# Hybrid layer: NSA, RWKV and MoBA heads, then gated convolutional feed-forward

A Trainium2 kernel in Tile, and a series of changes to it. Each change is traced through the code, then its result is given.

The kernel computes one layer over 512 tokens of width 1024, splitting matrix operands into high and low float32r parts for `mm3`. After the norm, a `while` loop interleaves projections from `fill` with two `rw_pair` generators, which advance by `N0` and `N1` segments a round, `rw_pair(1)` starting after a lag. Attention heads, the output projection and the feed-forward follow; `ab` and later `ab2` accumulate the two halves of the down projection over `NJ` = 22 steps. Many SBUF tiles share the tags `q`, `rk`, `t8` and `x`, and PSUM tiles the tags in `PB`. Tile supplies the semaphores, and a tile waits at its first write until its tag has a free slot.

## The inputs

The reference program's inputs, by name, type and shape:

~~~text
x: float32 [1, 512, 1024]
attn_norm: float32 [1, 1024]
w_in: float32 [1, 1024, 3218]
nsa_cmp_pos: float32 [1, 2, 32, 64]
nsa_cmp_w1: float32 [1, 2, 2048, 256]
nsa_cmp_w2: float32 [1, 2, 256, 64]
nsa_out_gain: float32 [1, 384]
rw_mu: float32 [1, 896]
rw_w0: float32 [1, 256]
rw_w2: float32 [1, 32, 256]
rw_a0: float32 [1, 256]
rw_a2: float32 [1, 32, 256]
rw_g2: float32 [1, 64, 256]
rw_k_k: float32 [1, 256]
rw_k_a: float32 [1, 256]
rw_r_k: float32 [1, 4, 64]
rw_lnx_w: float32 [1, 256]
rw_lnx_b: float32 [1, 256]
moba_out_gain: float32 [1, 384]
w_out: float32 [1, 1024, 1024]
ffn_norm: float32 [1, 1024]
ffn_w_in: float32 [1, 1024, 5632]
ffn_conv_w: float32 [1, 3, 2816]
ffn_conv_b: float32 [1, 2816]
ffn_w_out: float32 [1, 2816, 1024]
final_norm: float32 [1024]
~~~

## The kernel

This version passes the check below.

~~~python
from contextlib import ExitStack
import numpy as np
import concourse.bass as bass
import concourse.tile as tile
from concourse import mybir
from concourse._compat import with_exitstack
import concourse._compat as _compat
def _quiet(msg, *args, **kwargs):
    pass
_compat.warn_once_per_call_stack = _quiet
_compat.log.warn_once_per_call_stack = _quiet
try:
    bass.log.warn_once_per_call_stack = _quiet
except Exception:
    pass
MARKS = []
N0, N1, LAG = 4, 3, 1
F32 = mybir.dt.float32
F32R = mybir.dt.float32r
AF = mybir.ActivationFunctionType
OP = mybir.AluOpType
AX = mybir.AxisListType
S, D, KT, NT = 512, 1024, 8, 4
FF, NJ = 2816, 22
CH, NCH = 64, 8
NCMP = 31
BIGF = 1e30
EPS = 1e-6
LN_EPS = 64e-5
DECAY = 0.606531
COLS = {}
_n = 0
for _name, _w in (("attn_norm", 8), ("ffn_norm", 8), ("mu", 7), ("w0", 2), ("a0", 2), ("k_k", 2),
                  ("k_a", 2), ("r_k", 2), ("lnx_w", 2), ("lnx_b", 2), ("nsa_gain", 3),
                  ("moba_gain", 3), ("conv_w", 66), ("conv_b", 22), ("pos", 64), ("w2", 256)):
    COLS[_name] = (_n, _w)
    _n += _w
NCOLS = _n
CST = {}
_n = 0
for _name, _w in (("ident", 128), ("cmask", 512), ("armask", 128), ("offmask", 64), ("i64", 64),
                  ("bones", 128), ("cadd", 128), ("cmul", 128)):
    CST[_name] = (_n, _w)
    _n += _w
NCST = _n
T_R, T_K, T_V, T_LORA, T_KC, T_VC, T_Q, T_KS, T_KW, T_MQ, T_MK, T_MV = 0, 2, 4, 6, 7, 8, 9, 12, 13, 14, 17, 20
Q_BUFS, R_BUFS = 23, 22
def b3(ap, n):
    return ap[:, :, None].to_broadcast([ap.shape[0], ap.shape[1], n])
@with_exitstack
def hybrid_layer(ctx: ExitStack, tc: tile.TileContext, xT, cst, cols, lora, fgain, wA, wVn, cw1,
                 wO, wF, wG, out, dbg=None):
    nc = tc.nc
    act, dve, pool, pe, sp = nc.scalar, nc.vector, nc.gpsimd, nc.tensor, nc.sync
    sb = ctx.enter_context(tc.tile_pool(name="sb", bufs=1))
    ps = ctx.enter_context(tc.tile_pool(name="ps", bufs=1, space=bass.MemoryType.PSUM))
    dr = ctx.enter_context(tc.tile_pool(name="dr", bufs=2, space=bass.MemoryType.DRAM))
    def mark(label):
        MARKS.append((label, nc.cur_bb.bb.instructions[-1].name))
    def dump(name, ap):
        if dbg and name in dbg:
            sp.dma_start(dbg[name], ap)
    PB = {"mm": 2, "s": 3, "pt": 2, "ot": 1}
    def bank(tag, name=None):
        return ps.tile([128, 512], F32, name=name or tag, tag="b_" + tag, bufs=PB[tag])
    def q2(name, shape=(128, 512), dt=F32):
        return sb.tile(list(shape), dt, name=name, tag="q", bufs=Q_BUFS)
    def r2(name, shape=(128, 512), dt=F32):
        return sb.tile(list(shape), dt, name=name, tag="rk", bufs=R_BUFS)
    def xt(name, dt=F32R):
        return sb.tile([128, 512], dt, name=name, tag="x", bufs=16)
    xtn = xt
    def t8(name, shape, dt=F32):
        return sb.tile(list(shape), dt, name=name, tag="t8", bufs=4)
    def sm(name, n, tag="sm", bufs=12):
        return sb.tile([128, n], F32, name=name, tag=tag, bufs=bufs)
    xr = [r2(f"xr{k}") for k in range(KT)]
    colt = sb.tile([128, NCOLS], F32, name="colt")
    first = [T_LORA, T_R, T_K, T_V]
    fraw = [t8("fraw", (128, 1024)) for _ in first]
    def load_x(k):
        sp.dma_start(xr[k], xT[k * 128:(k + 1) * 128, :])
    load_x(0)
    sp.dma_start(colt, cols)
    sp.dma_start(fraw[0], wA[first[0]])
    for i in range(1, 4):
        load_x(2 * i - 1)
        sp.dma_start(fraw[i], wA[first[i]])
        load_x(2 * i)
    load_x(7)
    def col(name, i=0):
        o = COLS[name][0] + i
        return colt[:, o:o + 1]
    cstt = sb.tile([128, NCST], F32, name="cstt")
    lorat = sb.tile([128, 256], F32, name="lorat")
    def con(name):
        o, w = CST[name]
        return cstt[:, o:o + w]
    ident = con("ident")
    ones = sb.tile([128, 1], F32, name="ones")
    pool.memset(ones, 1.0)
    mhalf = sb.tile([128, 8], F32, name="mhalf")
    pool.memset(mhalf, -0.5)
    scanm = sb.tile([128, 512], F32, name="scanm")
    pool.memset(scanm, 1.0)
    pool.memset(scanm[:, 0:512:64], 0.0)
    omka = sb.tile([128, 2], F32, name="omka")
    rcol = sb.tile([128, 4], F32, name="rcol")
    wcnt = [0]
    def wunit(raw, w, dve_lo=True):
        hi = sb.tile([128, 512], F32R, name="whi", tag="whi", bufs=4)
        lo = sb.tile([128, 512], F32R, name="wlo", tag="wlo", bufs=4)
        act.copy(hi[:, :w], raw)
        wcnt[0] += 1
        (dve if dve_lo else pool).tensor_tensor(lo[:, :w], raw, hi[:, :w].bitcast(F32), op=OP.subtract)
        return hi, lo
    def wload(src, w=1024):
        raw = sb.tile([128, 1024], F32, name="wraw", tag="wraw", bufs=2)
        sp.dma_start(raw[:, :w], src)
        return raw
    def wtiles(src, n=8):
        raw = wload(src, n * 128)
        got = []
        for u in range(0, n, 4):
            m = min(4, n - u)
            hi, lo = wunit(raw[:, u * 128:(u + m) * 128], m * 128)
            for i in range(m):
                got.append((hi[:, i * 128:(i + 1) * 128], lo[:, i * 128:(i + 1) * 128]))
        return got
    def mm3(o, a, b, first, last):
        (ah, al), (bh, bl) = a, b
        pe.matmul(o, ah, bh, start=first, stop=False)
        pe.matmul(o, ah, bl, start=False, stop=False)
        pe.matmul(o, al, bh, start=False, stop=last)
    mark('norm')
    xh, xl = [], []
    acc = r2("acc")
    fw = [[] for _ in first]
    def first_unit(i, u):
        raw = fraw[i][:, u * 512:(u + 1) * 512]
        hi, lo = q2("fwh", dt=F32R), q2("fwl", dt=F32R)
        act.copy(hi, raw)
        (pool if u else dve).tensor_tensor(lo, raw, hi.bitcast(F32), op=OP.subtract)
        fw[i] += [(hi[:, j * 128:(j + 1) * 128], lo[:, j * 128:(j + 1) * 128]) for j in range(4)]
    for k in range(KT):
        h, l = xt("xh"), xt("xl")
        act.activation(h, xr[k], AF.Identity, scale=col("attn_norm", k))
        dve.scalar_tensor_tensor(l, xr[k], col("attn_norm", k), h.bitcast(F32), op0=OP.mult, op1=OP.subtract)
        xh.append(h)
        xl.append(l)
        if k % 2 == 0:
            first_unit(k // 2, 0)
        else:
            first_unit(k // 2, 1)
        if k == 0:
            act.activation(acc, xr[k], AF.Square)
        else:
            sq = r2("sq")
            if k % 2:
                pool.tensor_tensor(sq, xr[k], xr[k], op=OP.mult)
            else:
                act.activation(sq, xr[k], AF.Square)
            dve.tensor_tensor(acc, acc, sq, op=OP.add)
    def rstd_tokens(acc_t, rc, tag):
        p = bank(tag, "rs")
        for t in range(NT):
            pe.matmul(p[:, t:t + 1], acc_t[:, t * 128:(t + 1) * 128], ones, start=True, stop=True)
        ms = sm("ms", 4)
        dve.tensor_scalar(ms, p[:, 0:4], 1.0 / D, EPS, op0=OP.mult, op1=OP.add)
        pool.tensor_tensor(rc, ms, mhalf[:, 0:4], op=OP.pow)
        pb = bank(tag, "rb")
        for t in range(NT):
            pe.matmul(pb[:, t * 128:(t + 1) * 128], rc[:, t:t + 1].to_broadcast([128, 128]), ident,
                      start=True, stop=True)
        rb = sb.tile([128, 512], F32, name="rstdb", tag="rstdb", bufs=1)
        act.copy(rb, pb)
        return rb
    def proj_fm(i):
        p = bank("mm")
        w = wtiles(wA[i])
        for k in range(KT):
            mm3(p, w[k], (xh[k], xl[k]), k == 0, k == KT - 1)
        return p
    rstd_box = [None]
    def consts_late():
        sp.dma_start(cstt, cst)
        sp.dma_start(lorat, lora)
        dve.tensor_scalar(omka, colt[:, COLS["k_a"][0]:COLS["k_a"][0] + 2], -1.0, 1.0, op0=OP.mult, op1=OP.add)
    def rw_in(i, p=None):
        mark(f'rwproj{i}')
        if p is None:
            p = proj_fm(i)
        ex = r2("ex", (128, 513))
        pool.memset(ex[:, 0:1], 0.0)
        dve.tensor_tensor(ex[:, 1:513], p, rstd_box[0], op=OP.mult)
        d = r2("d")
        pool.tensor_tensor(d, ex[:, 0:512], ex[:, 1:513], op=OP.subtract)
        o = r2("rwin")
        dve.scalar_tensor_tensor(o, d, col("mu", i), ex[:, 1:513], op0=OP.mult, op1=OP.add)
        return o
    def rw_pair(p, r, k, v, L):
        ch = lambda t: t.rearrange("p (c t) -> p c t", c=NCH)
        rbank = lambda: bank("pt" if p == 0 else "s", "rw")
        mark(f'rwpre{p}')
        cs0 = p * 128
        pw, pa = rbank(), rbank()
        pe.matmul(pw, lorat[0:32, cs0:cs0 + 128], L[0:32], start=True, stop=True)
        sg = r2("sg")
        act.activation(sg, pw, AF.Sigmoid, bias=col("w0", p))
        pe.matmul(pa, lorat[32:64, cs0:cs0 + 128], L[32:64], start=True, stop=True)
        a = r2("a")
        act.activation(a, pa, AF.Sigmoid, bias=col("a0", p))
        pg = rbank()
        pe.matmul(pg, lorat[64:128, cs0:cs0 + 128], L[64:128], start=True, stop=True)
        g = r2("g")
        act.copy(g, pg)
        yield
        cs = r2("cs")
        dve.tensor_tensor_scan(cs, scanm, sg, 0.0, op0=OP.mult, op1=OP.add)
        E = r2("E", (128, NCH, CH + 1))
        pool.memset(E[:, :, 0:1], 1.0)
        act.activation(E[:, :, 1:CH + 1], ch(cs), AF.Exp, scale=-DECAY)
        Ei = r2("Ei")
        act.activation(Ei, cs, AF.Exp, scale=DECAY)
        yield
        sq = r2("ksq")
        act.activation(sq, k, AF.Square, scale=col("k_k", p))
        pss = rbank()
        for t in range(NT):
            pe.matmul(pss[:, 2 * t:2 * t + 2], sq[:, t * 128:(t + 1) * 128], con("bones")[:, 0:128:64],
                      start=True, stop=True)
        rn = sm("rn", 8)
        dve.tensor_scalar(rn, pss[:, 0:8], 1e-24, None, op0=OP.max)
        rn2 = sm("rn2", 8)
        pool.tensor_tensor(rn2, rn, mhalf, op=OP.pow)
        prn = rbank()
        for t in range(NT):
            rb = sb.tile([128, 2, 64], F32, name="rnb", tag="rnb", bufs=2)
            dve.tensor_copy(rb, b3(rn2[:, 2 * t:2 * t + 2], 64))
            pe.matmul(prn[:, t * 128:(t + 1) * 128], rb.rearrange("p a b -> p (a b)"), ident, start=True, stop=True)
        yield
        kkn = r2("kkn")
        dve.scalar_tensor_tensor(kkn, k, col("k_k", p), prn, op0=OP.mult, op1=OP.mult)
        t1 = r2("t1")
        dve.tensor_scalar(t1, a, col("k_a", p), omka[:, p:p + 1], op0=OP.mult, op1=OP.add)
        k2 = r2("k2")
        pool.tensor_tensor(k2, k, t1, op=OP.mult)
        yield
        big = t8("abk", (128, 4, 512))
        AR = big[:, 0:2, :]
        bb, kb = big[:, 2, :], big[:, 3, :]
        dve.scalar_tensor_tensor(ch(AR[:, 0, :]), ch(kkn), -1.0, E[:, :, 0:CH], op0=OP.mult, op1=OP.mult)
        dve.tensor_tensor(ch(AR[:, 1, :]), ch(r), E[:, :, 1:CH + 1], op=OP.mult)
        yield
        t2 = r2("t2")
        pool.tensor_tensor(t2, kkn, a, op=OP.mult)
        dve.tensor_tensor(bb, t2, Ei, op=OP.mult)
        dve.tensor_tensor(kb, k2, Ei, op=OP.mult)
        eC = sm("eC", 8)
        dve.tensor_copy(eC, E[:, :, CH])
        yield
        rb_ = r2("rb_")
        dve.scalar_tensor_tensor(rb_, r, col("r_k", p), k2, op0=OP.mult, op1=OP.mult)
        pbn = rbank()
        pe.matmul(pbn, con("bones"), rb_, start=True, stop=True)
        bv = r2("bv")
        dve.tensor_tensor(bv, pbn, v, op=OP.mult)
        R64 = ((0, 64), (64, 128))
        TS = lambda t: t.rearrange("p (c h x) -> p c h x", c=4, h=2)
        mark(f'rwG{p}')
        G = t8("G", (128, 4, 2, 2, 2, CH))
        for c0 in (0, 2):
            pbs = rbank(), rbank()
            for cc in (c0, c0 + 1):
                for j, src in ((0, bb), (1, kb)):
                    o = ((cc - c0) * 2 + j) * 128
                    for par, cp in ((0, 0), (1, 1), (0, 1), (1, 0)):
                        (r0, r1), (q0, q1) = R64[par], R64[cp]
                        c = 2 * cc + cp
                        pe.matmul(pbs[par][q0:q1, o:o + 128], src[r0:r1, c * 64:(c + 1) * 64],
                                  AR[r0:r1, :, c * 64:(c + 1) * 64], start=True, stop=True)
            yield
            for par in range(2):
                for k_ in range(2):
                    dve.tensor_tensor(G[:, c0 + k_, par].rearrange("p j a t -> p j (a t)"),
                                      pbs[par][:, k_ * 256:(k_ + 1) * 256].rearrange("p (j n) -> p j n", j=2),
                                      con("armask")[:, None, :].to_broadcast([128, 2, 128]), op=OP.mult)
        yield
        R = r2("R")
        for cc in range(4):
            pool.tensor_tensor(TS(R)[:, cc], G[:, cc, :, 0, 0, :], con("offmask")[:, None, :].to_broadcast([128, 2, CH]), op=OP.mult)
        mark(f'rwsub{p}')
        s1 = dr.tile([128, 4, 2, CH], F32, name="s1")
        sp.dma_start(s1, G[:, :, :, 0, 0, :])
        NB = sb.tile([64, 16, 16], F32, name="NB", tag="NB", bufs=1)
        for i in range(8):
            par, b = divmod(i, 4)
            r0 = par * 64 + 16 * b
            sp.dma_start(NB[i * 8:(i + 1) * 8], s1[r0:r0 + 16, :, :, 16 * b:16 * b + 16].rearrange("i c h j -> (c h) i j"))
        yield
        X = sb.tile([64, 16, 16], F32, name="X", tag="X", bufs=1)
        pool.memset(X, 0.0)
        pool.memset(X.rearrange("p i j -> p (i j)")[:, 0:256:17], 1.0)
        for kk in range(15, 0, -1):
            w = 16 - kk
            tmp = sb.tile([64, 16, 16], F32, name="stmp", tag="stmp", bufs=1)
            dve.tensor_tensor(tmp[:, 0:kk, 0:w], NB[:, 0:kk, kk:kk + 1].to_broadcast([64, kk, w]),
                              X[:, kk:kk + 1, kk:16].to_broadcast([64, kk, w]), op=OP.mult)
            dve.tensor_tensor(X[:, 0:kk, kk:16], X[:, 0:kk, kk:16], tmp[:, 0:kk, 0:w], op=OP.add)
        yield
        XX = sb.tile([64, 16, 16], F32, name="XX", tag="XX", bufs=1)
        dve.tensor_copy(XX, X.rearrange("p i j -> p j i"))
        yield
        Dv, DvT = r2("Dv"), r2("DvT")
        pool.memset(Dv, 0.0)
        pool.memset(DvT, 0.0)
        for src, dst in ((XX, DvT), (X, Dv)):
            s2 = dr.tile([64, 16, 16], F32, name="s2")
            sp.dma_start(s2, src)
            for i in range(8):
                par, b = divmod(i, 4)
                r0 = par * 64 + 16 * b
                sp.dma_start(ch(dst)[r0:r0 + 16, :, 16 * b:16 * b + 16],
                             s2[i * 8:(i + 1) * 8].rearrange("c i j -> i c j"))
        def tok(src):
            pb = rbank()
            for cc in range(4):
                pe.transpose(pb[:, cc * 128:(cc + 1) * 128], src[:, cc * 128:(cc + 1) * 128], ident)
            return pb
        def tt_(lhs, rhs, n=64):
            outs = []
            per = 512 // (2 * n)
            for c0 in range(0, 4, per):
                pb = rbank()
                for cc in range(c0, c0 + per):
                    for par in range(2):
                        o = ((cc - c0) * 2 + par) * n
                        for q0, q1 in R64:
                            pe.matmul(pb[q0:q1, o:o + n], lhs(cc, par)[q0:q1], rhs(cc, par)[q0:q1], start=True, stop=True)
                outs.append(pb)
            return outs
        mark(f'rwtok{p}')
        TM = t8("TM", (128, 4, 512))
        TA = TM[:, 0:2, :].rearrange("p a n -> p (a n)").rearrange("p (c h a t) -> p c h a t", c=4, h=2, a=2)
        MU = TM[:, 2:4, :].rearrange("p a n -> p (a n)").rearrange("p (c h a t) -> p c h a t", c=4, h=2, a=2)
        TAv, MUv = (z.rearrange("p c h a t -> p (c h) a t") for z in (TA, MU))
        act.copy(TAv[:, :, 0, :], ch(tok(AR[:, 0, :])))
        yield
        bt, kt, vt = r2("bt"), r2("kt"), r2("vt")
        act.copy(bt, tok(bb))
        yield
        act.copy(kt, tok(kb))
        act.copy(vt, tok(v))
        bt, kt, vt = TS(bt), TS(kt), TS(vt)
        yield
        pb, = tt_(lambda cc, h: G[:, cc, h, 1, 0, :], lambda cc, h: vt[:, cc, h, :])
        act.copy(TAv[:, :, 1, :], ch(pb))
        mark(f'rwinv{p}')
        yield
        QT = r2("QT")
        pb, = tt_(lambda cc, h: TS(R)[:, cc, h, :], lambda cc, h: TS(DvT)[:, cc, h, :])
        act.copy(QT, pb)
        Y = Dv
        for it in range(3):
            yield
            Yn = r2("Y")
            pb, = tt_(lambda cc, h: TS(QT)[:, cc, h, :], lambda cc, h: TS(Y)[:, cc, h, :])
            dve.tensor_tensor(Yn, pb, Dv, op=OP.add)
            Y = Yn
        yield
        for i, pb in enumerate(tt_(lambda cc, h: TS(Y)[:, cc, h, :], lambda cc, h: TA[:, cc, h], n=128)):
            act.copy(MU[:, 2 * i:2 * i + 2].rearrange("p c h a t -> p (c h a t)"), pb)
        mark(f'rwZ{p}')
        yield
        ZT, W0, rT = r2("ZT"), r2("W0"), r2("rT")
        CP = lambda t, cp: t.rearrange("p (c q x) -> p c q x", c=4, q=2)[:, :, cp, :]
        def tf_(terms):
            pbs = rbank(), rbank()
            for cc in range(4):
                for cp, par in ((0, 0), (1, 1), (0, 1), (1, 0)):
                    (r0, r1), (q0, q1) = R64[cp], R64[par]
                    for i, (lhs, rhs) in enumerate(terms):
                        pe.matmul(pbs[cp][q0:q1, cc * 64:(cc + 1) * 64], lhs(cc, par)[r0:r1], rhs(cc, par)[r0:r1],
                                  start=i == 0, stop=i == len(terms) - 1)
            return [pb[:, 0:256].rearrange("p (c x) -> p c x", c=4) for pb in pbs]
        for cp, pb in enumerate(tf_([(lambda cc, h: MU[:, cc, h, 0, :], lambda cc, h: bt[:, cc, h, :])])):
            dve.tensor_tensor(CP(ZT, cp), pb, con("i64")[:, None, :].to_broadcast([128, 4, CH]), op=OP.add)
        for cp, pb in enumerate(tf_([(lambda cc, h: bt[:, cc, h, :], lambda cc, h: MU[:, cc, h, 1, :]),
                                     (lambda cc, h: kt[:, cc, h, :], lambda cc, h: vt[:, cc, h, :])])):
            dve.tensor_tensor(CP(W0, cp), pb, b3(eC[:, cp:8:2], CH), op=OP.mult)
        for cp, pb in enumerate(tf_([(lambda cc, h: MU[:, cc, h, 0, :], lambda cc, h: G[:, cc, h, 0, 1, :])])):
            dve.tensor_tensor(CP(rT, cp), pb, CP(AR[:, 1, :], cp), op=OP.add)
        mark(f'rwchain{p}')
        yield
        St = [None, ch(W0)[:, 0, :]]
        Sall = r2("Sall")
        for c in range(1, NCH - 1):
            yield
            pb = rbank()
            for r0, r1 in R64:
                pe.matmul(pb[r0:r1, 0:64], ch(ZT)[r0:r1, c, :], St[c][r0:r1], start=True, stop=True)
            sn = ch(Sall)[:, c, :]
            dve.scalar_tensor_tensor(sn, pb[:, 0:64], eC[:, c:c + 1], ch(W0)[:, c, :], op0=OP.mult, op1=OP.add)
            St.append(sn)
        mark(f'rwO{p}')
        yield
        po = rbank()
        for cc in range(4):
            for par in range(2):
                o = (cc * 2 + par) * 64
                for j, rhs in ((0, MU[:, cc, par, 1, :]), (1, vt[:, cc, par, :])):
                    for q0, q1 in R64:
                        pe.matmul(po[q0:q1, o:o + 64], G[q0:q1, cc, par, j, 1, :], rhs[q0:q1], start=j == 0, stop=j == 1)
        O = r2("O")
        act.copy(O, po)
        yield
        pbs = rbank(), rbank()
        for cc in range(4):
            for par, cp in ((0, 0), (1, 1), (0, 1), (1, 0)):
                c = 2 * cc + cp
                if c:
                    (r0, r1), (q0, q1) = R64[par], R64[cp]
                    pe.matmul(pbs[par][q0:q1, cc * 64:(cc + 1) * 64], ch(rT)[r0:r1, c, :], St[c][r0:r1], start=True, stop=True)
        for par in range(2):
            pb = pbs[par][:, 0:256].rearrange("p (c x) -> p c x", c=4)
            Ov = TS(O)[:, :, par, :]
            dve.tensor_tensor(Ov[64:128, 0:1], Ov[64:128, 0:1], pb[64:128, 0:1], op=OP.add)
            dve.tensor_tensor(Ov[:, 1:4], Ov[:, 1:4], pb[:, 1:4], op=OP.add)
        yield
        mean, var, rs = sm("mean", 8), sm("var", 8), sm("rs", 8)
        dve.tensor_reduce(mean, ch(O), axis=AX.X, op=OP.add)
        dve.tensor_scalar(mean, mean, 1.0 / 64, None, op0=OP.mult)
        yield
        cen = r2("cen")
        dve.tensor_tensor(ch(cen), ch(O), b3(mean, CH), op=OP.subtract)
        csq = r2("csq")
        act.activation(csq, cen, AF.Square)
        yield
        dve.tensor_reduce(var, ch(csq), axis=AX.X, op=OP.add)
        dve.tensor_scalar(var, var, 1.0 / 64, LN_EPS, op0=OP.mult, op1=OP.add)
        pool.tensor_tensor(rs, var, mhalf, op=OP.pow)
        yield
        on = r2("on")
        dve.tensor_tensor(ch(on), ch(cen), b3(rs, CH), op=OP.mult)
        pt_ = tok(on)
        yield
        y = r2("y")
        act.activation(y, pt_, AF.Identity, scale=col("lnx_w", p), bias=col("lnx_b", p))
        pool.tensor_tensor(y, y, bv, op=OP.add)
        o = r2("o")
        dve.tensor_tensor(o, y, g, op=OP.mult)
        oh, ol = r2("oh", dt=F32R), r2("ol", dt=F32R)
        act.copy(oh, o)
        dve.tensor_tensor(ol, o, oh.bitcast(F32), op=OP.subtract)
        oT[3 + p] = oh, ol
    def evac_q(p):
        P = q2("P")
        dve.scalar_tensor_tensor(P, p, -0.125, rstd_box[0], op0=OP.mult, op1=OP.mult)
        res = []
        for lo, hi in ((0, 64), (64, 128)):
            t = q2("qt", dt=F32R)
            act.copy(t[lo:hi], P[lo:hi])
            dve.tensor_tensor(t[64 - lo:128 - lo], P[lo:hi], t[lo:hi].bitcast(F32), op=OP.subtract)
            res.append(t)
        return res
    def evac_k(p):
        P = q2("P")
        dve.tensor_tensor(P, p, rstd_box[0], op=OP.mult)
        kl = q2("kl", dt=F32R)
        res = []
        for lo, hi in ((0, 64), (64, 128)):
            t = q2("kk", dt=F32R)
            act.copy(t[lo:hi], P[lo:hi])
            act.copy(t[64 - lo:128 - lo], P[lo:hi])
            dve.tensor_tensor(kl[lo:hi], P[lo:hi], t[lo:hi].bitcast(F32), op=OP.subtract)
            res.append((t, kl, lo))
        return res
    def proj_v(w_ap, width, nh, gates=None):
        wt = []
        for u in range(4):
            raw = wload(w_ap[:, 2 * u * width:2 * (u + 1) * width], 2 * width)
            for i in range(2):
                hi = q2("vwh", (128, width), F32R)
                lo = q2("vwl", (128, width), F32R)
                r_ = raw[:, i * width:(i + 1) * width]
                act.copy(hi, r_)
                dve.tensor_tensor(lo, r_, hi.bitcast(F32), op=OP.subtract)
                wt.append((hi, lo))
        vv = [q2("vv", (128, NT, 2, 64), F32R) for _ in range(nh)]
        for t in range(NT):
            p = bank("mm")
            for k in range(KT):
                a = (xh[k][:, t * 128:(t + 1) * 128], xl[k][:, t * 128:(t + 1) * 128])
                mm3(p[:, 0:width], a, wt[k], k == 0, k == KT - 1)
            if gates is not None:
                act.activation(gates[:, t, :], p[:, nh * 64:nh * 64 + 18], AF.Sigmoid, scale=rcol[:, t:t + 1])
            for h in range(nh):
                src = p[:, h * 64:(h + 1) * 64]
                act.activation(vv[h][:, t, 0, :], src, AF.Identity, scale=rcol[:, t:t + 1])
                dve.scalar_tensor_tensor(vv[h][:, t, 1, :], src, rcol[:, t:t + 1], vv[h][:, t, 0, :].bitcast(F32),
                                         op0=OP.mult, op1=OP.subtract)
        return vv
    def proj_vt(i):
        p = proj_fm(i)
        P = q2("P")
        dve.tensor_tensor(P, p, rstd_box[0], op=OP.mult)
        pt_ = bank("mm")
        for t in range(NT):
            pe.transpose(pt_[:, t * 128:(t + 1) * 128], P[:, t * 128:(t + 1) * 128], ident)
        src = pt_.rearrange("p (t h d) -> p t h d", t=NT, h=2)
        vv = []
        for h in range(2):
            v = q2("vv", (128, NT, 2, 64), F32R)
            act.copy(v[:, :, 0, :], src[:, :, h, :])
            dve.tensor_tensor(v[:, :, 1, :], src[:, :, h, :], v[:, :, 0, :].bitcast(F32), op=OP.subtract)
            vv.append(v)
        return vv
    def head(qt, kk, vv, OP_, par, sums):
        kh, kl, lo = kk
        hi = lo + 64
        pth = t8("pth", (128, 13, 128), F32R)
        ptl = t8("ptl", (128, 13, 128), F32R)
        for i in range(NT):
            n = (i + 1) * 128
            s_ = bank("s")
            qs = slice(i * 128, (i + 1) * 128)
            pe.matmul(s_[:, 0:n], qt[:, qs], kh[:, 0:n], start=True, stop=False)
            pe.matmul(s_[:, 0:n], qt[lo:hi, qs], kl[lo:hi, 0:n], start=False, stop=True)
            P = sb.tile([128, 512], F32, name="prob", tag="prob", bufs=3)
            m = sm("m", 1)
            dve.tensor_tensor_reduce(out=P[:, 0:n], in0=s_[:, 0:n], in1=con("cmask")[:, 512 - n:512], scale=1.0,
                                     scalar=3e38, op0=OP.add, op1=OP.min, accum_out=m)
            act.activation(P[:, 0:n], P[:, 0:n], AF.Exp, bias=m, scale=-1.0, accum_out=sums[:, i, par:par + 1])
            t_ = bank("pt")
            for b in range(i + 1):
                pe.transpose(t_[:, b * 128:(b + 1) * 128], P[:, b * 128:(b + 1) * 128], ident)
            src = t_[:, 0:n].rearrange("p (b q) -> p b q", q=128)
            act.copy(pth[:, i:i + 3 * i + 1:3, :], src)
            dve.tensor_tensor(ptl[:, i:i + 3 * i + 1:3, :], src, pth[:, i:i + 3 * i + 1:3, :].bitcast(F32), op=OP.subtract)
        o = bank("ot")
        for b in range(NT):
            w = vv[:, b].rearrange("p a d -> p (a d)")
            for j, t in ((0, pth), (1, ptl)):
                pe.matmul(o[:, b * 128:512], w, t[:, 4 * b:3 * b + 4, :], start=b == 0 and j == 0,
                          stop=b == NT - 1 and j == 1)
        tmp = r2("otmp")
        act.copy(tmp[0:64], o[64:128])
        dve.tensor_tensor(OP_[par * 64:par * 64 + 64, :], o[0:64], tmp[0:64], op=OP.add)
    def pair_tokens(OPt, tag="ot"):
        o = bank(tag)
        for t in range(NT):
            pe.transpose(o[:, t * 128:(t + 1) * 128], OPt[:, t * 128:(t + 1) * 128], ident)
        return o
    def finish_pair(src, gain_col, r=None):
        sq = r2("sqo")
        act.activation(sq, src, AF.Square)
        ss, c0 = sm("ss", 8), sm("c0", 8)
        dve.tensor_reduce(ss, sq.rearrange("p (h d) -> p h d", d=64), axis=AX.X, op=OP.add)
        if r is not None:
            dve.tensor_tensor(ss, ss, r, op=OP.mult)
            dve.tensor_tensor(ss, ss, r, op=OP.mult)
        dve.tensor_scalar(ss, ss, 1.0 / 64, EPS, op0=OP.mult, op1=OP.add)
        pool.tensor_tensor(c0, ss, mhalf, op=OP.pow)
        if r is not None:
            dve.tensor_tensor(c0, c0, r, op=OP.mult)
        on = r2("ono")
        dve.tensor_tensor(on.rearrange("p (h d) -> p h d", d=64), src.rearrange("p (h d) -> p h d", d=64),
                          b3(c0, 64), op=OP.mult)
        pt_ = pair_tokens(on, "ot")
        oh, ol = (r2 if r is None else xtn)("oh", dt=F32R), (r2 if r is None else xtn)("ol", dt=F32R)
        act.activation(oh, pt_, AF.Identity, scale=gain_col)
        dve.scalar_tensor_tensor(ol, pt_, gain_col, oh.bitcast(F32), op0=OP.mult, op1=OP.subtract)
        return oh, ol
    def compress(i_tile, kv):
        p = proj_fm(i_tile)
        P = q2("cP")
        dve.tensor_tensor(P, p, rstd_box[0], op=OP.mult)
        o0 = COLS["pos"][0] + kv * 32
        bhl = []
        for half in range(2):
            blk = q2("blk", (128, 8, 2, 32))
            pool.memset(blk[:, :, :, NCMP:32], 0.0)
            for g in range(2):
                lo, hi = g * 64, g * 64 + 64
                v = P[lo:hi, 16 * half:16 * half + 496].rearrange("p (n a) -> p a n", a=16)
                for par in range(2):
                    pos = colt[lo:hi, o0 + par * 16 + half * 8:o0 + par * 16 + half * 8 + 8]
                    dve.tensor_tensor(blk[par * 64:par * 64 + 64, :, g, 0:NCMP], v[:, par:16:2, :], b3(pos, NCMP), op=OP.add)
            f = blk.rearrange("p a g n -> p a (g n)")
            for u in range(2):
                h = q2("bhl", (128, 4, 128), F32R)
                act.copy(h[:, :, 0:64], f[:, 4 * u:4 * u + 4])
                dve.tensor_tensor(h[:, :, 64:128], f[:, 4 * u:4 * u + 4], h[:, :, 0:64].bitcast(F32), op=OP.subtract)
                bhl.append(h)
        ph = bank("ot")
        for u in range(4):
            raw = wload(cw1[kv, :, u * 1024:(u + 1) * 1024])
            for v in range(2):
                hi, lo = wunit(raw[:, v * 512:(v + 1) * 512], 512)
                for i in range(2):
                    tp = u * 4 + v * 2 + i
                    pe.matmul(ph[:, 0:256], bhl[tp // 4][:, tp % 4, :], hi[:, i * 256:(i + 1) * 256], start=tp == 0, stop=False)
                    pe.matmul(ph[:, 0:256], bhl[tp // 4][:, tp % 4, :], lo[:, i * 256:(i + 1) * 256], start=False, stop=tp == 15)
        hl, hd, hg = q2("hl", (64, 256)), q2("hd", (64, 256)), q2("hg", (64, 256))
        act.copy(hl, ph[64:128, 0:256])
        dve.tensor_tensor(hd, ph[0:64, 0:256], hl, op=OP.add)
        dve.tensor_tensor(hg, hd, hd, op=OP.mult)
        dve.tensor_scalar(hg, hg, 0.044715, 1.0, op0=OP.mult, op1=OP.add)
        dve.tensor_tensor(hg, hg, hd, op=OP.mult)
        act.activation(hg, hg, AF.Tanh, scale=0.7978845608028654)
        dve.scalar_tensor_tensor(hd, hg, 1.0, hd, op0=OP.add, op1=OP.mult)
        pt_ = bank("ot")
        for t in range(2):
            pe.transpose(pt_[:, t * 64:(t + 1) * 64], hd[:, t * 128:(t + 1) * 128], ident[0:64, 0:64])
        hT = q2("hT", (128, 2, 64))
        act.mul(hT.rearrange("p a n -> p (a n)"), pt_[:, 0:128], 0.5)
        return hT
    def w2c(kv, t):
        o = COLS["w2"][0] + kv * 128 + t * 64
        return colt[:, o:o + 64]
    KC = sb.tile([128, 2, 2, 32], F32R, name="KC")
    Vbd = [sb.tile([64, 128], F32, name=f"Vbd{j}") for j in range(3)]
    def compress_k():
        hT = compress(T_KC, 0)
        p = bank("ot")
        for t in range(2):
            pe.matmul(p[0:64, 0:64], w2c(0, t), hT[:, t, :], start=t == 0, stop=t == 1)
        src = p[0:64, 0:64].rearrange("p (g n) -> p g n", g=2)
        act.copy(KC[0:64, :, 0, :], src)
        act.copy(KC[64:128, :, 0, :], src)
        for lo in (0, 64):
            dve.tensor_tensor(KC[lo:lo + 64, :, 1, :], src, KC[0:64, :, 0, :].bitcast(F32), op=OP.subtract)
    def compress_v():
        hT = compress(T_VC, 1)
        p = bank("ot")
        for a in range(2):
            for g in range(2):
                for t in range(2):
                    pe.matmul(p[a * 32:a * 32 + 32, g * 64:g * 64 + 64], hT[:, t, g * 32:g * 32 + 32], w2c(1, t),
                              start=t == 0, stop=t == 1)
        for j in range(3):
            pool.memset(Vbd[j], 0.0)
            for a in range(2):
                g = (2 * j + a) // 3
                act.copy(Vbd[j][a * 32:a * 32 + 32, a * 64:a * 64 + 64], p[a * 32:a * 32 + 32, g * 64:g * 64 + 64])
    def cmp_attention(qs, gates):
        PT = [q2("pct", (64, NT, 128)) for _ in range(3)]
        for i in range(NT):
            s_ = bank("s")
            for h in range(6):
                pe.matmul(s_[:, h * 64:h * 64 + 64], qs[h][:, i * 128:(i + 1) * 128],
                          KC[:, h // 3].rearrange("p a n -> p (a n)"), start=True, stop=True)
            sv = s_[:, 0:384].rearrange("p (h a n) -> p h a n", h=6, a=2)
            t = r2("ct", (128, 6, 32))
            ca, cm = con("cadd")[:, i * 32:(i + 1) * 32], con("cmul")[:, i * 32:(i + 1) * 32]
            dve.tensor_tensor(t, sv[:, :, 0, :], ca[:, None, :].to_broadcast([128, 6, 32]), op=OP.add)
            dve.tensor_tensor(t, t, sv[:, :, 1, :], op=OP.add)
            m, z = sm("cm", 6), sm("cz", 6)
            dve.tensor_reduce(m, t, axis=AX.X, op=OP.min)
            dve.tensor_tensor(t, t, b3(m, 32), op=OP.subtract)
            act.activation(t, t, AF.Exp, scale=-1.0)
            pool.tensor_tensor(t, t, cm[:, None, :].to_broadcast([128, 6, 32]), op=OP.mult)
            dve.tensor_reduce(z, t, axis=AX.X, op=OP.add)
            dve.tensor_scalar(z, z, 1e-30, None, op0=OP.max)
            dve.reciprocal(z, z)
            dve.tensor_tensor(z, z, gates[:, i, 0:18:3], op=OP.mult)
            dve.tensor_tensor(t, t, b3(z, 32), op=OP.mult)
            tp = bank("pt")
            for j in range(3):
                pe.transpose(tp[0:64, j * 128:(j + 1) * 128], t[:, 2 * j:2 * j + 2, :].rearrange("p h n -> p (h n)"), ident)
            for j in range(3):
                act.copy(PT[j][:, i, :], tp[0:64, j * 128:(j + 1) * 128])
        return PT
    consts_late()
    oT = [None] * 8
    fb = [bank("mm"), bank("mm"), bank("pt"), bank("ot")]
    mark('first')
    for k in range(KT):
        for i in range(4):
            mm3(fb[i], fw[i][k], (xh[k], xl[k]), k == 0, k == KT - 1)
    rstd_box[0] = rstd_tokens(acc, rcol, "s")
    L = rw_in(T_LORA, fb[0])
    act.activation(L[0:32], L[0:32], AF.Tanh)
    act.activation(L[64:128], L[64:128], AF.Sigmoid)
    rin0 = [rw_in(T_R, fb[1]), rw_in(T_K, fb[2]), rw_in(T_V, fb[3])]
    rin1 = []
    def run(g, n):
        for _ in range(n):
            try:
                next(g)
            except StopIteration:
                return True
        return False
    gates = sb.tile([128, NT, 18], F32, name="gates")
    qn, ks, kw, vn, mq, mk = [None] * 6, [], [], [], [], []
    def f_q(j):
        mark(f'nq{j}')
        qn[j], qn[3 + j] = evac_q(proj_fm(T_Q + j))
    def f_k(dst, t):
        mark('nk')
        dst += evac_k(proj_fm(t))
    def f_ck():
        mark('cmpk')
        compress_k()
    def f_cv():
        mark('cmpv')
        compress_v()
    def f_vn():
        mark('nv')
        vn.extend(proj_v(wVn, 274, 4, gates))
    fill = [lambda: rin1.append(rw_in(T_R + 1)), lambda: rin1.append(rw_in(T_K + 1)),
            lambda: rin1.append(rw_in(T_V + 1)), f_vn, f_ck, f_cv, lambda: f_q(0), lambda: f_q(1), lambda: f_q(2),
            lambda: f_k(ks, T_KS), lambda: f_k(kw, T_KW)]
    g0, g1 = rw_pair(0, *rin0, L), None
    d0 = d1 = False
    nf = 0
    while fill or not d0 or not d1:
        if fill:
            fill.pop(0)()
            nf += 1
            if nf == 3:
                g1 = rw_pair(1, *rin1, L)
        d0 = d0 or run(g0, N0)
        if g1 is not None and nf >= 3 + LAG:
            d1 = d1 or run(g1, N1)
    for p in range(2):
        dump(f"orw{p}", oT[3 + p][0].bitcast(F32))
    mark('cmpatt')
    PcT = cmp_attention(qn, gates)
    def f_mqk(j):
        mark(f'mqk{j}')
        mq.extend(evac_q(proj_fm(T_MQ + j)))
        mk.extend(evac_k(proj_fm(T_MK + j)))
    for j in range(3):
        mark(f'nsa{j}')
        ob = []
        for b, kk in ((1, ks), (2, kw)):
            OPt = r2("OPt")
            sums = sm("sums", 8, bufs=12).rearrange("p (t h) -> p t h", h=2)
            for par in range(2):
                h = 2 * j + par
                head(qn[h], kk[h // 3], vn[(b - 1) * 2 + h // 3], OPt, par, sums)
            c = sm("coef", 8).rearrange("p (t h) -> p t h", h=2)
            dve.reciprocal(c, sums)
            o1 = 6 * j + b
            dve.tensor_tensor(c, c, gates[:, :, o1:o1 + 4:3], op=OP.mult)
            o = pair_tokens(OPt)
            t = r2("ob")
            dve.tensor_tensor(t.rearrange("p (h d) -> p h d", d=64), o.rearrange("p (h d) -> p h d", d=64),
                              b3(c.rearrange("p t h -> p (t h)"), 64), op=OP.mult)
            ob.append(t)
        pool.tensor_tensor(ob[0], ob[0], ob[1], op=OP.add)
        oc = bank("ot")
        for i in range(NT):
            pe.matmul(oc[:, i * 128:(i + 1) * 128], PcT[j][:, i, :], Vbd[j], start=True, stop=True)
        dve.tensor_tensor(ob[0], ob[0], oc, op=OP.add)
        oT[j] = finish_pair(ob[0], col("nsa_gain", j))
        dump(f"onsa{j}", oT[j][0].bitcast(F32))
        f_mqk(j)
    mark('mv')
    mv = []
    for j in range(3):
        mv += proj_vt(T_MV + j)
    def wout(dm, k0, k1):
        p = bank("mm")
        w = wtiles(wO[dm][:, k0 * 128:k1 * 128], k1 - k0)
        for k in range(k0, k1):
            mm3(p, w[k - k0], oT[k], k == k0, k == k1 - 1)
        return p
    for j in range(3):
        OPt = r2("OPt")
        sums = sm("sums", 8, bufs=12).rearrange("p (t h) -> p t h", h=2)
        for par in range(2):
            h = 2 * j + par
            mark(f'moba{h}')
            head(mq[h], mk[h], mv[h], OPt, par, sums)
        r = sm("coef", 8)
        dve.reciprocal(r, sums.rearrange("p t h -> p (t h)"))
        oT[5 + j] = finish_pair(pair_tokens(OPt), col("moba_gain", j), r)
        dump(f"omoba{j}", oT[5 + j][0].bitcast(F32))
    x2 = []
    for dm in range(KT):
        mark(f'woutA{dm}')
        p = wout(dm, 0, 5)
        t, xr2 = q2("x2"), q2("xr2")
        sp.dma_start(xr2, xT[dm * 128:(dm + 1) * 128, :])
        dve.tensor_tensor(t, p, xr2, op=OP.add)
        x2.append(t)
    h2 = []
    acc2 = q2("acc2")
    for dm in range(KT):
        mark(f'woutB{dm}')
        p = wout(dm, 5, 8)
        dve.tensor_tensor(x2[dm], p, x2[dm], op=OP.add)
        h, l = xt("x2h"), xt("x2l")
        act.activation(h, x2[dm], AF.Identity, scale=col("ffn_norm", dm))
        dve.scalar_tensor_tensor(l, x2[dm], col("ffn_norm", dm), h.bitcast(F32), op0=OP.mult, op1=OP.subtract)
        h2.append((h, l))
        if dm == 0:
            act.activation(acc2, x2[dm], AF.Square)
        else:
            sq = q2("sq2")
            act.activation(sq, x2[dm], AF.Square)
            dve.tensor_tensor(acc2, acc2, sq, op=OP.add)
        dump(f"x2_{dm}", x2[dm])
    acts = []
    rb2 = [None]
    def gate_up(j):
        mark(f'gu{j}')
        pu, pg = bank("s"), bank("mm")
        for s_, p in ((1, pg), (0, pu)):
            w = wtiles(wF[j, s_])
            for k in range(KT):
                mm3(p, w[k], h2[k], k == 0, k == KT - 1)
        if j == 0:
            rb2[0] = rstd_tokens(acc2, sb.tile([128, 4], F32, name="rcol2"), "ot")
        ge = r2("ge", (128, 514))
        pool.memset(ge[:, 0:2], 0.0)
        dve.tensor_tensor(ge[:, 2:514], pg, rb2[0], op=OP.mult)
        c = r2("cv")
        act.activation(c, ge[:, 2:514], AF.Identity, scale=col("conv_w", 44 + j), bias=col("conv_b", j))
        dve.scalar_tensor_tensor(c, ge[:, 1:513], col("conv_w", 22 + j), c, op0=OP.mult, op1=OP.add)
        dve.scalar_tensor_tensor(c, ge[:, 0:512], col("conv_w", j), c, op0=OP.mult, op1=OP.add)
        act.activation(c, c, AF.Silu)
        pool.tensor_tensor(c, c, rb2[0], op=OP.mult)
        dve.tensor_tensor(c, c, pu, op=OP.mult)
        if j < 8:
            if j % 2 == 0:
                acts8.append(t8("act8", (128, 4, 512), F32R))
            b = acts8[-1]
            h, l = b[:, 2 * (j % 2), :], b[:, 2 * (j % 2) + 1, :]
        else:
            h, l = (q2 if j < 19 else r2)("acth", dt=F32R), (q2 if j < 19 else r2)("actl", dt=F32R)
        act.copy(h, c)
        dve.tensor_tensor(l, c, h.bitcast(F32), op=OP.subtract)
        acts.append((h, l))
    acts8 = []
    ab = [bank("pt"), bank("pt"), bank("ot"), bank("s")]
    def down(j, half, banks, w, tts=range(NT)):
        for t in tts:
            a = tuple(z[:, t * 128:(t + 1) * 128] for z in acts[j])
            mm3(banks[t], a, w, j == 0, j == NJ - 1)
    def w_down(j, half):
        raw = wload(wG[j][:, half * 512:(half + 1) * 512], 512)
        return wunit(raw[:, 0:512], 512)
    x2t = {}
    def x2_tokens():
        for half in range(2):
            for t in range(NT):
                p = bank("s")
                for i in range(4):
                    pe.transpose(p[:, i * 128:(i + 1) * 128], x2[half * 4 + i][:, t * 128:(t + 1) * 128], ident)
                o = r2("x2t")
                act.copy(o, p)
                x2t[t, half] = o
    gate_up(0)
    x2_tokens()
    for j in range(NJ):
        if j + 1 < NJ:
            gate_up(j + 1)
        mark(f'down{j}')
        down(j, 0, ab, w_down(j, 0))
    ssum = [sm("ssum", 2, bufs=12) for _ in range(NT)]
    fg = xt("fg0", F32), xt("fg1", F32)
    for half in range(2):
        sp.dma_start(fg[half], fgain[:, half * 512:(half + 1) * 512].to_broadcast([128, 512]))
    def fin(t, half, p):
        y = x2t[t, half]
        dve.tensor_tensor(y, p, y, op=OP.add)
        scr = r2("scr")
        act.activation(scr, y, AF.Square, accum_out=ssum[t][:, half:half + 1])
    for t in range(NT):
        fin(t, 0, ab[t])
    NR = 8
    ab2 = [bank("mm"), bank("mm"), bank("s"), bank("s")]
    for j in range(NJ - NR):
        mark(f'down2_{j}')
        down(j, 1, ab2, w_down(j, 1))
    mark('tail')
    wr = []
    for j in range(NJ - NR, NJ):
        raw = wload(wG[j][:, 512:1024], 512)
        hi, lo = xt("w2h"), xt("w2l")
        act.copy(hi, raw[:, 0:512])
        dve.tensor_tensor(lo, raw[:, 0:512], hi.bitcast(F32), op=OP.subtract)
        wr.append((hi, lo))
    for t in range(NT):
        for j in range(NJ - NR, NJ):
            down(j, 1, ab2, wr[j - NJ + NR], (t,))
        fin(t, 1, ab2[t])
        ms = sm("fms", 1)
        dve.tensor_tensor(ms, ssum[t][:, 0:1], ssum[t][:, 1:2], op=OP.add)
        dve.tensor_scalar(ms, ms, 1.0 / D, EPS, op0=OP.mult, op1=OP.add)
        rf = sm("frs", 1)
        pool.tensor_tensor(rf, ms, mhalf[:, 0:1], op=OP.pow)
        for half in range(2):
            y = x2t[t, half]
            dve.scalar_tensor_tensor(y, y, rf, fg[half], op0=OP.mult, op1=OP.mult)
            sp.dma_start(out[0, t * 128:(t + 1) * 128, half * 512:(half + 1) * 512], y)
def _constants():
    c = np.zeros((128, NCST), np.float32)
    p = np.arange(128)
    def put(name, a):
        o, w = CST[name]
        c[:, o:o + w] = a.reshape(128, w)
    put("ident", np.eye(128, dtype=np.float32))
    m = np.zeros((128, 512), np.float32)
    m[:, 384:] = np.where(np.arange(128)[None, :] > p[:, None], np.float32(BIGF), 0)
    put("cmask", m)
    s, t = (p % 64)[:, None], np.arange(64)[None, :]
    put("armask", np.stack([s < t, s <= t], 1).astype(np.float32))
    put("offmask", (s // 16 < t // 16).astype(np.float32))
    put("i64", (s == t).astype(np.float32))
    put("bones", (p[:, None] // 64 == p[None, :] // 64).astype(np.float32))
    n = np.arange(32)
    tok = np.arange(4)[None, :, None] * 128 + p[:, None, None]
    ok = (n * 16 + 31 <= tok) & (n < NCMP)
    put("cadd", np.where(ok, np.float32(0), np.float32(BIGF)))
    put("cmul", ok.astype(np.float32))
    return c
def _kt(w):
    k, n = w.shape
    return w.reshape(k // 128, 128, n).transpose(1, 0, 2)
def _layout(x, attn_norm, w_in, nsa_cmp_pos, nsa_cmp_w1, nsa_cmp_w2, nsa_out_gain, rw_mu, rw_w0, rw_w2, rw_a0,
            rw_a2, rw_g2, rw_k_k, rw_k_a, rw_r_k, rw_lnx_w, rw_lnx_b, moba_out_gain, w_out, ffn_norm, ffn_w_in,
            ffn_conv_w, ffn_conv_b, ffn_w_out, final_norm):
    cols = np.zeros((128, NCOLS), np.float32)
    def put(name, a):
        o, w = COLS[name]
        cols[:, o:o + w] = np.asarray(a).reshape(128, w)
    per = lambda v: np.asarray(v).reshape(-1, 128).T
    for name, v in (("attn_norm", attn_norm), ("ffn_norm", ffn_norm), ("mu", rw_mu), ("w0", rw_w0), ("a0", rw_a0),
                    ("k_k", rw_k_k), ("k_a", rw_k_a), ("r_k", rw_r_k), ("lnx_w", rw_lnx_w), ("lnx_b", rw_lnx_b),
                    ("nsa_gain", nsa_out_gain), ("moba_gain", moba_out_gain), ("conv_w", ffn_conv_w),
                    ("conv_b", ffn_conv_b)):
        put(name, per(v))
    ps = nsa_cmp_pos[0].reshape(2, 16, 2, 64).transpose(3, 0, 2, 1).reshape(64, 64)
    put("pos", np.concatenate([ps, ps], 0))
    put("w2", nsa_cmp_w2[0].reshape(2, 2, 128, 64).transpose(2, 0, 1, 3))
    w = w_in[0]
    ar = np.arange
    order = [ar(1170 + 128 * i, 1298 + 128 * i) for i in range(7)]
    order += [ar(384, 512), ar(512, 640)]
    order += [np.concatenate([ar(64 * j, 64 * j + 64), ar(192 + 64 * j, 256 + 64 * j)]) for j in range(3)]
    order += [ar(640, 768), ar(896, 1024)]
    order += [ar(2066 + 128 * j, 2194 + 128 * j) for j in range(9)]
    wA = np.stack([_kt(w[:, o]).reshape(128, 1024) for o in order])
    wVn = _kt(w[:, np.concatenate([ar(768, 896), ar(1024, 1170)])]).reshape(128, -1)
    cw1 = nsa_cmp_w1[0].reshape(2, 16, 128, 256).transpose(0, 2, 1, 3).reshape(2, 128, 4096)
    wO = w_out[0].reshape(8, 128, 8, 128).transpose(2, 1, 0, 3).reshape(8, 128, 1024)
    wF = ffn_w_in[0].reshape(8, 128, 2, NJ, 128).transpose(3, 2, 1, 0, 4).reshape(NJ, 2, 128, 1024)
    wG = ffn_w_out[0].reshape(NJ, 128, 1024)
    lora = np.concatenate([rw_w2[0], rw_a2[0], rw_g2[0]], 0)
    d = dict(xT=x[0].T, cst=_constants(), cols=cols, lora=lora, fgain=final_norm[None], wA=wA, wVn=wVn,
             cw1=cw1, wO=wO, wF=wF, wG=wG)
    return {k: np.ascontiguousarray(v) for k, v in d.items()}
def kernel(**inputs):
    import concourse.bacc as _bacc
    from concourse.bass_utils import run_bass_kernel_spmd as _run
    host = _layout(**{k: np.asarray(v) for k, v in inputs.items()})
    nc = _bacc.Bacc("TRN2", target_bir_lowering=False, num_devices=1)
    arrays, args = {}, {}
    for name, a in host.items():
        arrays[f"in_{name}_dram"] = a
        args[name] = nc.dram_tensor(f"in_{name}_dram", a.shape, mybir.dt.from_np(a.dtype), kind="ExternalInput").ap()
    args["out"] = nc.dram_tensor("out_0_dram", (1, S, D), F32, kind="ExternalOutput").ap()
    with tile.TileContext(nc) as tc:
        hybrid_layer(tc, **args)
    r = _run(nc, [arrays], core_ids=[0])
    return r.results[0]["out_0_dram"]
~~~

## The check

Each version is built for the chip and then run in the instruction-level simulator with its race detector on. The run must end, and the outputs must be finite and agree with the reference within bounds. A version can fail by a data race (a PSUM bank conflict among them), a semaphore race, a deadlock, NaN or inf, wrong values, a read of memory that it has not written, or a refusal by the build. The simulator fills memory that was never written with NaN and refuses most reads of bytes that still belong to an earlier tile. Tile gives a tile its slot at its first write; tiles of one tag take their slots in the order in which the code first writes them, while other ready work may be reordered; a deadlock over slots is found when the kernel is built.

## Change 1, to the kernel above

~~~diff
--- before.py
+++ after.py
@@ -14,7 +14,7 @@
 except Exception:
     pass
 MARKS = []
-N0, N1, LAG = 4, 3, 1
+N0, N1, LAG = 3, 3, 2
 F32 = mybir.dt.float32
 F32R = mybir.dt.float32r
 AF = mybir.ActivationFunctionType
@@ -60,7 +60,7 @@
     def dump(name, ap):
         if dbg and name in dbg:
             sp.dma_start(dbg[name], ap)
-    PB = {"mm": 2, "s": 3, "pt": 2, "ot": 1}
+    PB = {"mm": 2, "s": 2, "pt": 1, "ot": 1, "rw": 2}
     def bank(tag, name=None):
         return ps.tile([128, 512], F32, name=name or tag, tag="b_" + tag, bufs=PB[tag])
     def q2(name, shape=(128, 512), dt=F32):
@@ -200,7 +200,7 @@
         return o
     def rw_pair(p, r, k, v, L):
         ch = lambda t: t.rearrange("p (c t) -> p c t", c=NCH)
-        rbank = lambda: bank("pt" if p == 0 else "s", "rw")
+        rbank = lambda: bank("rw" if p == 0 else "s", "rw")
         mark(f'rwpre{p}')
         cs0 = p * 128
         pw, pa = rbank(), rbank()
@@ -592,7 +592,7 @@
                 act.copy(h[:, :, 0:64], f[:, 4 * u:4 * u + 4])
                 dve.tensor_tensor(h[:, :, 64:128], f[:, 4 * u:4 * u + 4], h[:, :, 0:64].bitcast(F32), op=OP.subtract)
                 bhl.append(h)
-        ph = bank("ot")
+        ph = bank("pt")
         for u in range(4):
             raw = wload(cw1[kv, :, u * 1024:(u + 1) * 1024])
             for v in range(2):
@@ -678,7 +678,7 @@
     for k in range(KT):
         for i in range(4):
             mm3(fb[i], fw[i][k], (xh[k], xl[k]), k == 0, k == KT - 1)
-    rstd_box[0] = rstd_tokens(acc, rcol, "s")
+    rstd_box[0] = rstd_tokens(acc, rcol, "rw")
     L = rw_in(T_LORA, fb[0])
     act.activation(L[0:32], L[0:32], AF.Tanh)
     act.activation(L[64:128], L[64:128], AF.Sigmoid)
@@ -835,7 +835,7 @@
         dve.tensor_tensor(l, c, h.bitcast(F32), op=OP.subtract)
         acts.append((h, l))
     acts8 = []
-    ab = [bank("pt"), bank("pt"), bank("ot"), bank("s")]
+    ab = [bank("pt"), bank("ot"), bank("rw"), bank("rw")]
     def down(j, half, banks, w, tts=range(NT)):
         for t in tts:
             a = tuple(z[:, t * 128:(t + 1) * 128] for z in acts[j])
~~~

The change gives `rw_pair(0)` a new two-bank PSUM tag `rw`, shrinks `s` and `pt`, moves `ph`, `rstd_tokens` and `ab` to other tags, and alters `N0` and `LAG`. Two things are to be checked: whether `fb`, `ph` and the four `ab` banks each obtain a slot that can be freed, and whether the new interleaving leaves every `rk` and `t8` tile a reachable release.

`PB` sums to 2 + 2 + 1 + 1 + 2 = 8 one-bank tiles, and the Trainium skill's page "PSUM — Partial Sum Buffer" gives eight banks per partition. `fb` takes both `mm` slots, `pt` and `ot`; `rstd_tokens` works in `rw` and reads none of them, so each `rw_in` can read its bank and free it. `ph` follows `fb[2]` in `pt` and is freed by `hl` and `hd`. `ab` takes `pt`, `ot` and both `rw` slots; `gate_up(0)` uses `ot` in `rstd_tokens` before `down(0)` writes `ab`, and from then until `fin` `gate_up` writes only `s` and `mm`, so all four sums complete. `rw_pair(1)` leaves at most two `s` tiles unread at a time, so two slots serve it.

A generator has at most 10 `rk` tiles live, at `k2`; two need 20 of 22. In `t8`, pair 0 first writes `big`, `G`, `TM` in rounds 2, 3, 5 and pair 1 in rounds 6, 7, 9.

With four slots, pair 1's `G` waits for pair 0's `big`, last read for `rT` in round 8. Pair 1's `TM` waits for pair 0's `G` or `TM`, both last read by `po` in round 10. Those reads use `rw` banks and nothing that depends on the waiting tile, so both waits end.

Verdict: it passes the check.

Result: the version passed the check.

## Change 2, on top of change 1

~~~diff
--- before.py
+++ after.py
@@ -14,7 +14,7 @@
 except Exception:
     pass
 MARKS = []
-N0, N1, LAG = 3, 3, 2
+N0, N1, LAG = 4, 3, 1
 F32 = mybir.dt.float32
 F32R = mybir.dt.float32r
 AF = mybir.ActivationFunctionType
~~~

The change sets `N0` and `LAG` back to 4 and 1, so both `rw_pair` generators advance on the earlier schedule over the new PSUM tags. Two things are to be checked: whether the `t8` and `rk` tiles of both generators are first written in an order that always permits a release, and whether the two-slot tags `rw` and `s` cover each generator's `rbank` pairs.

With `N0` = 4, pair 0 first writes `big` and `G` in round 2 and `TM` in round 4. `nf >= 3 + LAG` starts pair 1 in round 4, and its `big` comes in round 5, which fills the four `t8` slots. Each round runs `g0` before `g1`. In round 6 pair 0 computes `rT`, the last reader of its `big`, and pair 1 then writes `G`. In round 8 pair 0 issues `po`, the last reader of its `G` and `TM`, and pair 1 then writes `TM`. Code order never has more than four live `t8` tiles. In `rk` each generator peaks at 10, at `k2`, so 20 of 22 slots suffice; `L` is last read in pair 1's first segment.

Inside the loop only pair 0 writes `rw` and only pair 1 writes `s`. The widest uses are `pbs` for `G`, `tt_` with `n=128` (`per` = 2, two tiles), `tf_`, and `pbs` after `O`. Each is two tiles, and each pair is read before the next `rbank` tile is written. Two slots cover every use.

Verdict: it passes the check.

Result: the version passed the check.

## Change 3, on top of change 1

~~~diff
--- before.py
+++ after.py
@@ -678,7 +678,7 @@
     for k in range(KT):
         for i in range(4):
             mm3(fb[i], fw[i][k], (xh[k], xl[k]), k == 0, k == KT - 1)
-    rstd_box[0] = rstd_tokens(acc, rcol, "rw")
+    rstd_box[0] = rstd_tokens(acc, rcol, "s")
     L = rw_in(T_LORA, fb[0])
     act.activation(L[0:32], L[0:32], AF.Tanh)
     act.activation(L[64:128], L[64:128], AF.Sigmoid)
~~~

The change makes the first `rstd_tokens` call take its two PSUM tiles from tag `s` instead of `rw`. Two things are to be checked: whether both `s` tiles are read out and released before `rw_pair(1)` first writes its `rbank` tiles there, and whether `rstd_tokens` can finish while the four `fb` banks still hold their sums in `mm`, `pt` and `ot`.

`rstd_tokens` first writes two `s` tiles, `p` named "rs" and `pb` named "rb", and `s` has two slots. `dve.tensor_scalar(ms, p[:, 0:4], ...)` is the only reader of the first, and `act.copy(rb, pb)` of the second. No earlier line writes `s`, so neither tile waits for a slot. `rw_pair(1)` first runs when `nf >= 3 + LAG`, in round 5. Its `pw` and `pa` come after both tiles in the order of the tag, and the two reads depend on nothing in that generator. Both slots are released before it needs them.

The `fb` sums occupy `mm` twice, `pt` and `ot`. `rstd_tokens` reads `acc`, `ones`, `mhalf` and `ident`, and writes `ms`, `rcol` and `rstdb` in SBUF; it needs no `fb` bank and no slot of those three tags. Once `rstd_box[0]` exists, the four `rw_in` calls multiply their banks by it and free them. Pair 0 meanwhile has both `rw` slots to itself, and once it ends they are free for `ab[2]` and `ab[3]`.

Verdict: it passes the check.

Result: the version passed the check.

## Change 4, on top of change 1

~~~diff
--- before.py
+++ after.py
@@ -709,8 +709,8 @@
         mark('nv')
         vn.extend(proj_v(wVn, 274, 4, gates))
     fill = [lambda: rin1.append(rw_in(T_R + 1)), lambda: rin1.append(rw_in(T_K + 1)),
-            lambda: rin1.append(rw_in(T_V + 1)), f_vn, f_ck, f_cv, lambda: f_q(0), lambda: f_q(1), lambda: f_q(2),
-            lambda: f_k(ks, T_KS), lambda: f_k(kw, T_KW)]
+            lambda: rin1.append(rw_in(T_V + 1)), f_ck, f_cv, lambda: f_q(0), lambda: f_q(1), lambda: f_q(2),
+            lambda: f_k(ks, T_KS), lambda: f_k(kw, T_KW), f_vn]
     g0, g1 = rw_pair(0, *rin0, L), None
     d0 = d1 = False
     nf = 0
~~~

The change moves `f_vn` from fourth place to the end of the `fill` list, after the compression, query and key projections. Two things are to be checked: whether `gates` and `vn` are written before `cmp_attention` and `head` read them, and whether the `Q_BUFS` slots hold the sixteen `vwh`/`vwl` tiles and the `vv` tiles beside the `q` tiles live at that point.

The `while` loop continues until `fill` is empty, and `f_vn` is the eleventh entry. `cmp_attention` and every `head` call stand after the loop, so code order still writes `gates` and `vn` before their readers.

At `f_vn` three `evac_q` calls have left six `qt` tiles, and two `evac_k` calls four `kk` and two `kl`: 12 `q` slots. `proj_v` keeps all sixteen `vwh`/`vwl` tiles until the last pass of its `t` loop, and 12 + 16 = 28 exceeds 23. The eleven free slots go to five full pairs and the sixth `vwh`; the sixth `vwl` waits.

Without it the sums for `t` = 0 and 1 stop at `k` = 5 and hold both `mm` slots. `t` = 2 gets no bank, so no weight tile has its last read. The other twelve wait for `head`. `cmp_attention` needs `gates`, which those sums fill; its `tp` precedes every `t_` in `pt`. The heads stop with three `prob` and two `s` tiles held, keeping `qt`, `kk` and `kl` live. No `q` slot is released.

Verdict: it deadlocks.

Result: the version deadlocked.

~~~text
DeadlockException: Deadlock detected!
Tile mm_1885 (needed by I-1886, InstMatmult from kernel.py::132) is waiting for a slot of tag 'b_mm' of pool 'ps' (bufs=2); all of that tag's slots are held by mm_1817, mm_1851.
Tile wraw_2667 (needed by I-2668, InstDMACopy from kernel.py::119) is waiting for a slot of tag 'wraw' (without tag= or offset=, a tile's tag is its name) of pool 'sb' (bufs=2); all of that tag's slots are held by wraw_1793, wraw_1803.
Tile vwl_1800 (needed by I-1802, InstTensorTensor from kernel.py::487) is waiting for a slot of tag 'q' of pool 'sb' (bufs=23); all of that tag's slots are held by kk_1556, kk_1560, kk_1666, kk_1670, kl_1555, kl_1665, qt_1096, qt_1099, qt_1210, qt_1213, qt_1362, qt_1365, vwh_1775, vwh_1779, vwh_1785, vwh_1789, vwh_1795, vwh_1799, vwl_1776, vwl_1780, vwl_1786, vwl_1790, vwl_1796.
[cut]
~~~

## Change 5, on top of change 1

~~~diff
--- before.py
+++ after.py
@@ -592,7 +592,7 @@
                 act.copy(h[:, :, 0:64], f[:, 4 * u:4 * u + 4])
                 dve.tensor_tensor(h[:, :, 64:128], f[:, 4 * u:4 * u + 4], h[:, :, 0:64].bitcast(F32), op=OP.subtract)
                 bhl.append(h)
-        ph = bank("pt")
+        ph = bank("ot")
         for u in range(4):
             raw = wload(cw1[kv, :, u * 1024:(u + 1) * 1024])
             for v in range(2):
~~~

The change returns the accumulator `ph` in `compress` from the `pt` bank to the `ot` bank. Two things are to be checked: whether `hl` and `hd` finish reading `ph` without needing the later `ot` tiles `pt_` and `p`, and whether the single `ot` slot is released by `fb[3]`, and by each `compress` call, before the next `ph` is first written.

`ph` is read by `act.copy(hl, ph[64:128, 0:256])` and by the `hd` addition, which reads `ph[0:64, 0:256]` and `hl`. Both write `q` tiles: beside the four `vv` tiles, `compress` uses at most eleven (`cP`, two `blk`, four `bhl`, `hl`, `hd`, `hg`, `hT`), so 15 of 23 slots. Neither read touches `pt_` or `p`. The transposes into `pt_` read `hd`, so they follow both reads by data, and `ph` is free by then.

The `ot` slot passes in code order through `fb[3]`, then `ph`, `pt_`, `p` of `compress_k`, then the same three of `compress_v`. `rw_in(T_V, fb[3])` reads the first before the loop starts, with `rstd_box[0]` computed in `rw`. `pt_` ends with the `act.mul` into `hT`. `p` ends with the writes of `KC`, or of `Vbd` in the second call. Each tile's last reader depends on no later tile of the tag, so one slot serves all seven. No other line in the `fill` loop writes `ot`.

Verdict: it passes the check.

Result: the version passed the check.
